# Layer-1 norm staging buffer, zero-fill of the expert output scratch, and Pool/PE ordering around the layer-1 QKV stage

A Trainium2 kernel in raw Bass, reviewed for correctness before it was run.

## The reference

~~~python
import jax, jax.numpy as jnp
from jax import lax
import numpy as np
D_MODEL = 1024
BATCH = 1
SEQ = 128
DEPTH = 2
DEC_BATCH = 1
DEC_SEQ = 512
PAST_LEN = 128
GRID_W = 64
N_MIXERS = 2
N_MLA_LAYERS = (DEPTH + 1) // 2
N_NAT_LAYERS = DEPTH // 2
MLA_HEADS = 16
MLA_NOPE_DIM = 64
MLA_ROPE_DIM = 32
MLA_V_DIM = 64
MLA_Q_LORA = 384
MLA_KV_LORA = 256
MLA_IN_DIM = MLA_Q_LORA + MLA_KV_LORA + MLA_ROPE_DIM
MLA_SCALE = (MLA_NOPE_DIM + MLA_ROPE_DIM) ** -0.5
ROPE_THETA = 10000.0
NAT_HEADS = 16
NAT_HEAD_DIM = D_MODEL // NAT_HEADS
NAT_SCALE = NAT_HEAD_DIM ** -0.5
WIN_H = 8
WIN_W = 16
Q_COLS = WIN_W
K_COLS = 2 * WIN_W
N_COL_BLOCKS = GRID_W // Q_COLS
N_EXPERTS = 16
N_GROUPS = 4
EXPERTS_PER_GROUP = N_EXPERTS // N_GROUPS
TOPK_GROUPS = 1
TOP_K = 2
D_EXPERT = 256
Q_BLOCK = 128
NORM_EPS = 1e-6
NEG_INF = -1e30
kernel_name = 'hybrid_mla_natten_grouped_moe_diffusion_step'
def rmsnorm(x, g):
    xf = x.astype(jnp.float32)
    xf = xf * lax.rsqrt(jnp.mean(xf * xf, axis=-1, keepdims=True) + NORM_EPS)
    return (xf * g.astype(jnp.float32)).astype(x.dtype)
def ada_modulation(cond, w, b):
    mod = jax.nn.silu(cond) @ w + b
    return [m[:, None, :] for m in jnp.split(mod, 6, axis=-1)]
def modulate(h, shift, scale):
    return h * (1.0 + scale) + shift
def axial_rope_angles(n_tokens):
    t = jnp.arange(n_tokens)
    row = (t // GRID_W).astype(jnp.float32)
    col = (t % GRID_W).astype(jnp.float32)
    n_freq = MLA_ROPE_DIM // 4
    inv_freq = ROPE_THETA ** (-jnp.arange(n_freq, dtype=jnp.float32) / n_freq)
    return row[:, None] * inv_freq, col[:, None] * inv_freq
def rotate_pairs(x, ang):
    x1, x2 = jnp.split(x, 2, axis=-1)
    cos = jnp.cos(ang).astype(x.dtype)
    sin = jnp.sin(ang).astype(x.dtype)
    return jnp.concatenate([x1 * cos - x2 * sin, x1 * sin + x2 * cos], axis=-1)
def apply_axial_rope(x, ang_row, ang_col):
    half = MLA_ROPE_DIM // 2
    return jnp.concatenate([rotate_pairs(x[..., :half], ang_row),
                            rotate_pairs(x[..., half:], ang_col)], axis=-1)
def blocked_attention(q, k, v, scale):
    B, S, H, Dk = q.shape
    nb = S // Q_BLOCK
    qb = jnp.moveaxis(q.reshape(B, nb, Q_BLOCK, H, Dk), 1, 0)
    def one_block(q_blk):
        s = jnp.einsum('bqhd,bkhd->bhqk', q_blk, k).astype(jnp.float32) * scale
        p = jax.nn.softmax(s, axis=-1).astype(v.dtype)
        return jnp.einsum('bhqk,bkhd->bqhd', p, v)
    out = lax.map(one_block, qb)
    return jnp.moveaxis(out, 0, 1).reshape(B, S, H, v.shape[-1])
def mla_compress(h, w_in, q_norm, w_uq, kv_norm):
    B, S, _ = h.shape
    lat = h @ w_in
    c_q = lat[..., :MLA_Q_LORA]
    c_kv = lat[..., MLA_Q_LORA:MLA_Q_LORA + MLA_KV_LORA]
    k_rope = lat[..., MLA_Q_LORA + MLA_KV_LORA:]
    q = (rmsnorm(c_q, q_norm) @ w_uq).reshape(B, S, MLA_HEADS, MLA_NOPE_DIM + MLA_ROPE_DIM)
    return q, rmsnorm(c_kv, kv_norm), k_rope
def mla_attend(q, c_kv, k_rope, w_ukv, w_o):
    B, S = q.shape[0], q.shape[1]
    T = c_kv.shape[1]
    kv = (c_kv @ w_ukv).reshape(B, T, MLA_HEADS, MLA_NOPE_DIM + MLA_V_DIM)
    k_nope, v = kv[..., :MLA_NOPE_DIM], kv[..., MLA_NOPE_DIM:]
    k = jnp.concatenate([k_nope, jnp.broadcast_to(k_rope[:, :, None, :], (B, T, MLA_HEADS, MLA_ROPE_DIM))], axis=-1)
    o = blocked_attention(q, k, v, MLA_SCALE)
    return o.reshape(B, S, MLA_HEADS * MLA_V_DIM) @ w_o
def nat_qkv(h, w_qkv):
    B, S, _ = h.shape
    q, k, v = jnp.split(h @ w_qkv, 3, axis=-1)
    shp = (B, S, NAT_HEADS, NAT_HEAD_DIM)
    return q.reshape(shp), k.reshape(shp), v.reshape(shp)
def neighbourhood_attention(q, k, v, k_ctx, v_ctx, rpb):
    B, S, H, Dh = q.shape
    rows = S // GRID_W
    kh = min(WIN_H, rows)
    r = np.arange(rows)
    row_idx = np.clip(r - kh // 2, 0, rows - kh)[:, None] + np.arange(kh)
    cb = np.arange(N_COL_BLOCKS)
    col_idx = np.clip(cb * Q_COLS - WIN_W // 2, 0, GRID_W - K_COLS)[:, None] + np.arange(K_COLS)
    q_col = cb[:, None] * Q_COLS + np.arange(Q_COLS)
    q_cs = np.clip(q_col - WIN_W // 2, 0, GRID_W - WIN_W)
    valid = (col_idx[:, None, :] >= q_cs[:, :, None]) & (col_idx[:, None, :] < q_cs[:, :, None] + WIN_W)
    d_row = row_idx - r[:, None] + (WIN_H - 1)
    d_col = np.clip(col_idx[:, None, :] - q_col[:, :, None] + (WIN_W - 1), 0, 2 * WIN_W - 2)
    bias = rpb.astype(jnp.float32)[:, d_row[:, None, None, :, None], d_col[None, :, :, None, :]]
    bias = jnp.where(valid[None, None, :, :, None, :], bias, NEG_INF)
    bias = bias.reshape(H, rows, N_COL_BLOCKS, Q_COLS, kh * K_COLS)
    qg = q.reshape(B, rows, N_COL_BLOCKS, Q_COLS, H, Dh)
    kg = k.reshape(B, rows, GRID_W, H, Dh)[:, row_idx][:, :, :, col_idx]
    vg = v.reshape(B, rows, GRID_W, H, Dh)[:, row_idx][:, :, :, col_idx]
    s_loc = jnp.einsum('brnqhd,brankhd->bhrnqak', qg, kg).astype(jnp.float32)
    s_loc = s_loc.reshape(B, H, rows, N_COL_BLOCKS, Q_COLS, kh * K_COLS) * NAT_SCALE + bias
    s_ctx = jnp.einsum('brnqhd,bchd->bhrnqc', qg, k_ctx).astype(jnp.float32) * NAT_SCALE
    p = jax.nn.softmax(jnp.concatenate([s_loc, s_ctx], axis=-1), axis=-1).astype(v.dtype)
    n_loc = kh * K_COLS
    p_loc = p[..., :n_loc].reshape(B, H, rows, N_COL_BLOCKS, Q_COLS, kh, K_COLS)
    p_ctx = p[..., n_loc:]
    o = (jnp.einsum('bhrnqak,brankhd->brnqhd', p_loc, vg)
         + jnp.einsum('bhrnqc,bchd->brnqhd', p_ctx, v_ctx))
    return o.reshape(B, S, H * Dh)
def grouped_moe(h, w_router, router_bias, w_gate, w_up, w_down):
    shp = h.shape
    t = h.reshape(-1, shp[-1])
    T = t.shape[0]
    scores = jax.nn.sigmoid((t @ w_router).astype(jnp.float32))
    biased = scores + router_bias.astype(jnp.float32)
    grp = biased.reshape(T, N_GROUPS, EXPERTS_PER_GROUP)
    group_score = jnp.sum(lax.top_k(grp, 2)[0], axis=-1)
    _, top_group = lax.top_k(group_score, TOPK_GROUPS)
    group_mask = jnp.sum(jax.nn.one_hot(top_group, N_GROUPS, dtype=jnp.float32), axis=1)
    expert_mask = jnp.repeat(group_mask, EXPERTS_PER_GROUP, axis=-1) > 0
    _, top_e = lax.top_k(jnp.where(expert_mask, biased, NEG_INF), TOP_K)
    w_sel = jnp.take_along_axis(scores, top_e, axis=-1)
    w_sel = w_sel / jnp.sum(w_sel, axis=-1, keepdims=True)
    gates = jnp.sum(jax.nn.one_hot(top_e, N_EXPERTS, dtype=jnp.float32) * w_sel[..., None], axis=1)
    act = jax.nn.silu(jnp.einsum('td,edf->tef', t, w_gate)) * jnp.einsum('td,edf->tef', t, w_up)
    act = act * gates.astype(act.dtype)[..., None]
    return jnp.einsum('tef,efd->td', act, w_down).reshape(shp)
def setup_inputs(seed: int = 0) -> dict:
    key = jax.random.key(seed)
    ks = jax.random.split(key, 27)
    nrm = jax.random.normal
    f32 = jnp.float32
    D = D_MODEL
    return {
        'x_prompt': nrm(ks[0], (BATCH, SEQ, D), f32),
        'x_sample': nrm(ks[1], (DEC_BATCH, DEC_SEQ, D), f32),
        'cache_mla_ckv': nrm(ks[2], (DEC_BATCH, N_MLA_LAYERS, PAST_LEN, MLA_KV_LORA), f32),
        'cache_mla_krope': nrm(ks[3], (DEC_BATCH, N_MLA_LAYERS, PAST_LEN, MLA_ROPE_DIM), f32),
        'cache_nat_k': nrm(ks[4], (DEC_BATCH, N_NAT_LAYERS, PAST_LEN, NAT_HEADS, NAT_HEAD_DIM), f32),
        'cache_nat_v': nrm(ks[5], (DEC_BATCH, N_NAT_LAYERS, PAST_LEN, NAT_HEADS, NAT_HEAD_DIM), f32),
        'c': nrm(ks[6], (DEC_BATCH, D), f32),
        'c_ctx': nrm(ks[7], (D,), f32),
        'w_ada': nrm(ks[8], (DEPTH, D, 6 * D), f32) * (0.5 * D ** -0.5),
        'b_ada': nrm(ks[9], (DEPTH, 6 * D), f32) * 0.02,
        'norm_mix': 1.0 + 0.02 * nrm(ks[10], (DEPTH, D), f32),
        'norm_ffn': 1.0 + 0.02 * nrm(ks[11], (DEPTH, D), f32),
        'norm_final': 1.0 + 0.02 * nrm(ks[12], (D,), f32),
        'mla_w_in': nrm(ks[13], (N_MLA_LAYERS, D, MLA_IN_DIM), f32) * D ** -0.5,
        'mla_q_norm': 1.0 + 0.02 * nrm(ks[14], (N_MLA_LAYERS, MLA_Q_LORA), f32),
        'mla_w_uq': nrm(ks[15], (N_MLA_LAYERS, MLA_Q_LORA, MLA_HEADS * (MLA_NOPE_DIM + MLA_ROPE_DIM)), f32) * MLA_Q_LORA ** -0.5,
        'mla_kv_norm': 1.0 + 0.02 * nrm(ks[16], (N_MLA_LAYERS, MLA_KV_LORA), f32),
        'mla_w_ukv': nrm(ks[17], (N_MLA_LAYERS, MLA_KV_LORA, MLA_HEADS * (MLA_NOPE_DIM + MLA_V_DIM)), f32) * MLA_KV_LORA ** -0.5,
        'mla_w_o': nrm(ks[18], (N_MLA_LAYERS, MLA_HEADS * MLA_V_DIM, D), f32) * (MLA_HEADS * MLA_V_DIM) ** -0.5,
        'nat_w_qkv': nrm(ks[19], (N_NAT_LAYERS, D, 3 * D), f32) * D ** -0.5,
        'nat_rpb': nrm(ks[20], (N_NAT_LAYERS, NAT_HEADS, 2 * WIN_H - 1, 2 * WIN_W - 1), f32) * 0.1,
        'nat_w_o': nrm(ks[21], (N_NAT_LAYERS, D, D), f32) * D ** -0.5,
        'w_router': nrm(ks[22], (D, N_EXPERTS), f32) * D ** -0.5,
        'router_bias': nrm(ks[23], (N_EXPERTS,), f32) * 0.01,
        'moe_w_gate': nrm(ks[24], (DEPTH, N_EXPERTS, D, D_EXPERT), f32) * D ** -0.5,
        'moe_w_up': nrm(ks[25], (DEPTH, N_EXPERTS, D, D_EXPERT), f32) * D ** -0.5,
        'moe_w_down': nrm(ks[26], (DEPTH, N_EXPERTS, D_EXPERT, D), f32) * D_EXPERT ** -0.5,
    }
def reference(x_prompt, x_sample, cache_mla_ckv, cache_mla_krope, cache_nat_k, cache_nat_v,
              c, c_ctx, w_ada, b_ada, norm_mix, norm_ffn, norm_final,
              mla_w_in, mla_q_norm, mla_w_uq, mla_kv_norm, mla_w_ukv, mla_w_o,
              nat_w_qkv, nat_rpb, nat_w_o, w_router, router_bias,
              moe_w_gate, moe_w_up, moe_w_down):
    B, S, D = x_prompt.shape
    n_lat = x_sample.shape[1]
    ang_row, ang_col = axial_rope_angles(n_lat)
    xc, xs = x_prompt, x_sample
    new_ckv, new_krope, new_k, new_v = [], [], [], []
    for layer in range(DEPTH):
        sh_a_c, sc_a_c, g_a_c, sh_f_c, sc_f_c, g_f_c = ada_modulation(c_ctx[None, :], w_ada[layer], b_ada[layer])
        sh_a_s, sc_a_s, g_a_s, sh_f_s, sc_f_s, g_f_s = ada_modulation(c, w_ada[layer], b_ada[layer])
        hc = modulate(rmsnorm(xc, norm_mix[layer]), sh_a_c, sc_a_c)
        hs = modulate(rmsnorm(xs, norm_mix[layer]), sh_a_s, sc_a_s)
        j = layer // N_MIXERS
        if layer % N_MIXERS == 0:
            q_c, ckv_c, kr_c = mla_compress(hc, mla_w_in[j], mla_q_norm[j], mla_w_uq[j], mla_kv_norm[j])
            out_c = mla_attend(q_c, ckv_c, kr_c, mla_w_ukv[j], mla_w_o[j])
            new_ckv.append(ckv_c)
            new_krope.append(kr_c)
            q_s, ckv_s, kr_s = mla_compress(hs, mla_w_in[j], mla_q_norm[j], mla_w_uq[j], mla_kv_norm[j])
            q_s = jnp.concatenate([q_s[..., :MLA_NOPE_DIM],
                                   apply_axial_rope(q_s[..., MLA_NOPE_DIM:], ang_row[:, None, :], ang_col[:, None, :])], axis=-1)
            kr_s = apply_axial_rope(kr_s, ang_row, ang_col)
            out_s = mla_attend(q_s,
                               jnp.concatenate([ckv_s, cache_mla_ckv[:, j]], axis=1),
                               jnp.concatenate([kr_s, cache_mla_krope[:, j]], axis=1),
                               mla_w_ukv[j], mla_w_o[j])
        else:
            q_c, k_c, v_c = nat_qkv(hc, nat_w_qkv[j])
            out_c = blocked_attention(q_c, k_c, v_c, NAT_SCALE).reshape(B, S, D) @ nat_w_o[j]
            new_k.append(k_c)
            new_v.append(v_c)
            q_s, k_s, v_s = nat_qkv(hs, nat_w_qkv[j])
            out_s = neighbourhood_attention(q_s, k_s, v_s, cache_nat_k[:, j], cache_nat_v[:, j], nat_rpb[j]) @ nat_w_o[j]
        xc = xc + g_a_c * out_c
        xs = xs + g_a_s * out_s
        hc = modulate(rmsnorm(xc, norm_ffn[layer]), sh_f_c, sc_f_c)
        hs = modulate(rmsnorm(xs, norm_ffn[layer]), sh_f_s, sc_f_s)
        xc = xc + g_f_c * grouped_moe(hc, w_router, router_bias, moe_w_gate[layer], moe_w_up[layer], moe_w_down[layer])
        xs = xs + g_f_s * grouped_moe(hs, w_router, router_bias, moe_w_gate[layer], moe_w_up[layer], moe_w_down[layer])
    y_prompt = rmsnorm(xc, norm_final)
    y_sample = rmsnorm(xs, norm_final)
    return (y_prompt, y_sample, jnp.stack(new_ckv, axis=1), jnp.stack(new_krope, axis=1),
            jnp.stack(new_k, axis=1), jnp.stack(new_v, axis=1))
_drawn_inputs = setup_inputs
def setup_inputs(seed=0):
    import zlib
    import numpy as np
    out = dict(_drawn_inputs(seed))
    spreads = {}
    factors = {'cache_mla_krope': 3.547,
     'norm_mix': 2.925,
     'norm_final': 8.266,
     'mla_q_norm': 6.083,
     'mla_kv_norm': 2.739,
     'nat_rpb': 6.993,
     'cache_nat_k': 8.0,
     'cache_nat_v': 8.0}
    for name, (base, spread) in spreads.items():
        noise = np.random.default_rng([zlib.crc32(name.encode()), seed]).standard_normal(out[name].shape)
        drawn = base * np.exp(spread * noise) if base else spread * noise
        out[name] = __import__('jax').numpy.asarray(drawn.astype(out[name].dtype))
    for name, factor in factors.items():
        out[name] = (out[name] * factor).astype(out[name].dtype)
    return out
~~~

## The kernel before

This version failed with a data race:

~~~text
RaceCondition: Single-core race (core 0)
WRITE(big) without proper synchronization with prior op READ(big) which is PE instruction #2387, but this WRITE is only synchronized with PE instructions through #2378.
Prior Instruction I-4051 :  PE Matmult wait:S[norm_hT_dve]>=15 out=[dt.float32@PS_set+1024:[[4096, 128], [1, 128]]] in=[dt.float32@const_set:[[1078, 128], [1, 128]], dt.float32@big_set+10368:[[20480, 128], [1, 128]]] start_tensor_calc=True stop_tensor_calc=True is_transpose=True tile_size=(128, 128) tile_position=(0, 0) 
Current Instruction I-6997 : ACT Activation wait:S[vproj_done]>=1 out=[dt.float32@big_set+10240:[[20480, 128], [1, 512]]] in=[dt.float32@PS_set+2048:[[4096, 128], [1, 512]], 0, 1, 0] func=ActivationFunctionType.Copy  update:S[vproj_taken_act]++1
~~~

Parts that the change does not touch are left out, as marked.

~~~python
from contextlib import ExitStack
import numpy as np
import concourse.bass as bass
from concourse import mybir
F32 = mybir.dt.float32
I32 = mybir.dt.int32
U32 = mybir.dt.uint32
ALU = mybir.AluOpType
ACT = mybir.ActivationFunctionType
AXX = mybir.AxisListType.X
P = 128
D = 1024
KD = D // P
NT = 5
CTX = 4
TOK = NT * P
DEPTH = 2
GRID_W, ROWS = 64, 8
H = 16
NOPE, ROPE, VD = 64, 32, 64
QD = NOPE + ROPE
QL, KVL = 384, 256
IN_DIM = QL + KVL + ROPE
MLA_SCALE = float(QD) ** -0.5
NAT_SCALE = 64.0 ** -0.5
E, G4, DE = 16, 4, 256
EPS = 1e-6
NEG = -1e30
LOCAL = 256
KEY0 = [0, 64, 192, 256]
VARIANT = [0, 1, 1, 2]
TOEP = 63
TSTART = [31, 23, 15]
TLEN = TOEP * 8
XTILES = 9
MAXT = E + XTILES
SLOTS = (MAXT + 1) * P
NH = 768
MZ = 1340
C_ID, C_TRI, C_ONE = 0, 128, 256
C_MASK = 384
C_COS, C_SIN = 896, 960
C_TOK = 1024
# ... lines 44 to 46 left out
C_EPS = 1073
C_EVEN = 1074
NCONST = 1078
# ... lines 50 to 74 left out
def build(nc, a, o):
    with ExitStack() as ctx:
        def sem(name):
            return ctx.enter_context(nc.semaphore(name))
        def sb(name, n, parts=P, dt=F32):
            return ctx.enter_context(nc.sbuf_tensor(name, [parts, n], dt))
        const = sb("const", NCONST)
        X = sb("resid", NT * D)
        W = sb("weights", 3 * 4096)
        HT = sb("ht", KD * TOK)
        R = sb("rows", 6 * D)
        BIG = sb("big", 20480)
# ... lines 87 to 91 left out
        latG = sb("latG", QL + KVL)
        st = sb("stats", 160)
        rt = sb("route", 1340 + 96)
        rti = sb("slot_of", 2 * NT, P, U32)
# ... lines 96 to 98 left out
        PS = ctx.enter_context(nc.psum_tensor("PS", [P, 8 * 512], F32))
# ... lines 100 to 102 left out
        tri = const[:, C_TRI:C_TRI + P]
        def x_(t):
            return X[:, t * D:(t + 1) * D]
        def row(i):
            return R[:, i * D:(i + 1) * D]
        def w_(slot, k, n):
            return W[:, slot * 4096:slot * 4096 + k * n].rearrange("p (k n) -> p k n", k=k)
        def big(off, n, k=None):
            assert off + n <= 20480
            v = BIG[:, off:off + n]
            return v if k is None else v.rearrange("p (k n) -> p k n", k=k)
        def bank(b, n=512, at=0):
            return PS[:, b * 512 + at:b * 512 + at + n]
        hT = HT[:, :].rearrange("p (k t) -> p k t", k=KD)
        OT = hT
        HB = [big(7296 + i * D, D) for i in range(NT)]
        tmpw = [big(13824 + i * 512, 512) for i in range(2)]
        lat = big(7680, NT * IN_DIM, NT)
        q = big(0, 7680, NT)
        kTh = [big(7680 + i * 768, 768) for i in range(4)]
        qTh = [big(10752 + i * 640, 640) for i in range(4)]
        mv = big(13824, 6144, 6)
        krw = big(19968, 192, 6)
        cqT = R[:, 0:1920].rearrange("p (k t) -> p k t", k=3)
        ckvT = R[:, 1920:3456].rearrange("p (k t) -> p k t", k=2)
        Pm = [[R[:, 3456 + (2 * i + j) * 640:3456 + (2 * i + j + 1) * 640] for j in range(2)] for i in range(2)]
        PTm = [R[:, 0:1280], rt[:, 0:1280]]
        ckc = R[:, 5376:5632]
        ropet = rt[:, 0:1024].rearrange("p (n h x i) -> p n h x i", n=4, h=H, x=2)
        qT = big(0, 5120, KD)
        kT = big(5120, 5120, KD)
        nv = big(10240, 5120, NT)
        nvs = big(15360, 3072, 3)
        kcr = big(15360, 1024)
        kout = big(16384, 1024)
        nvc = big(18432, 1024)
        kcT = big(19456, 1024, KD)
        biasb = [R[:, i * 1152:(i + 1) * 1152].rearrange("p (v k) -> p v k", v=3) for i in range(4)]
        Pn = [[W[:, 4096 + (2 * i + j) * 384:4096 + (2 * i + j + 1) * 384] for j in range(2)] for i in range(3)]
        PTn = [[W[:, 6400 + (2 * i + j) * 384:6400 + (2 * i + j + 1) * 384] for j in range(2)] for i in range(2)]
        gat = HB[0:2]
        gatT = big(11776, D, KD)
        sig = big(12800, DE)
        actv = big(13056, DE)
        actT = big(13312, DE, 2)
        yb = [big(13568 + i * D, D) for i in range(2)]
        cy = [[big(t * D, D), big(14592 + t * D, D)] for t in range(NT)]
        vecs = big(7000, P)
        toep = BIG[0:H, 12416:12416 + 2 * ROWS * TOEP * ROWS].rearrange("h (v r d a) -> h v r d a", v=2, r=ROWS, a=ROWS)
        rpbs = BIG[0:H, 4500:4500 + 31 * 15].rearrange("h (d r) -> h d r", r=15)
        rpbr = rpbs[:, ::-1, :]
        zero = big(3400, D)
        modD = nc.dram_tensor("modrows", [DEPTH, 2, 6 * D], F32).ap()
        toepD = nc.dram_tensor("toeplitz", [H, 2 * ROWS, TLEN], F32).ap()
        hD = [nc.dram_tensor(f"hrows{l}", [TOK, D], F32).ap() for l in range(DEPTH)]
        slotD = [nc.dram_tensor(f"slots{l}", [SLOTS, 2], F32).ap() for l in range(DEPTH)]
        yD = nc.dram_tensor("yrows", [MAXT * P, D], F32).ap()
        s_const, s_x, s_vec, s_par, s_ck = (sem(n) for n in ("const_in", "x_in", "vec_in", "gains_and_router_in", "mlacache_in"))
        s_yz, s_toep, s_toepd, s_rpb = (sem(n) for n in (
            "scratch_zeroed", "toep_built", "toep_stored", "rpb_in"))
        s_vt, s_vc, s_cond, s_sg = (sem(n) for n in ("vec_transposed", "vec_copied", "cond_ready", "cond_sigmoid"))
        s_dve, s_pool, s_act = sem("dve_chain"), sem("pool_chain"), sem("act_chain")
        NORMS = ("m0", "f0", "m1", "f1", "fin")
# ... lines 166 to 168 left out
        STORED = ("f0", "f1", "fin")
# ... lines 170 to 191 left out
        ORDER = (CTX, 0, 1, 2, 3)
        NW = H // 2 * NT
        QK = tuple(range(8, 16)) + tuple(range(8))
        ADA_QK = (0, 2, 5, 7)
        WIN = ((0, 0), (1, 0), (0, 1), (1, 1), (2, 0), (2, 1), (3, 0), (3, 1), (4, 0), (4, 1))
        RB = 6 * 512 + 256
# ... lines 198 to 215 left out
        LOADS = [[("ada", 0, j) for j in range(4)] + [("win", 0, 0), ("win", 0, 1), ("uq", 0, 0), ("uq", 0, 1), ("ukv", 0, 0)]
# ... lines 217 to 219 left out
        SLOTS_ = [[0, 1, 2, 0, 1, 2, 0, 1, 2] + [0, 1] * 4 + [0, 1] + [2] * 4,
# ... lines 221 to 249 left out
        def _(sp):
# ... lines 251 to 262 left out
            for n in range(len(LOADS[0])):
# ... lines 264 to 267 left out
                if n == 0:
                    for t in range(NT):
                        sp.dma_start(x_(t), a["x"][t * P:(t + 1) * P, :]).then_inc(s_x, 16)
            def bias_in_head(h):
                for v in range(3):
# ... lines 273 to 275 left out
            for l in range(DEPTH):
# ... lines 277 to 289 left out
                else:
                    sp.wait_ge(s_toepd, 16)
                    sp.wait_ge(x_rdy, upto("m1", NT) - NT)
                    for h in range(4):
                        bias_in_head(h)
# ... lines 295 to 327 left out
        def _(pool):
# ... lines 329 to 342 left out
            def add_shift(s):
                for t in range(NT):
                    pool.wait_ge(n_ha, upto(s, t + 1))
                    pool.tensor_tensor(HB[t][:, 0:NH], HB[t][:, 0:NH], row(2 + t // CTX)[:, 0:NH], ALU.add).then_inc(n_h, 1)
            link(pool.memset(adab[:, :], 0.0))
            pool.dma_start(rpbs.rearrange("h d r -> h (d r)"), a["rpb"]).then_inc(s_rpb, 16)
            link(pool.memset(zero, 0.0))
            pool.dma_start(latG[:, 0:QL], bass.AP(a["qnorm"].tensor, 0, [[0, P], [1, QL]])).then_inc(s_par, 16)
            pool.dma_start(latG[:, QL:QL + KVL], bass.AP(a["kvnorm"].tensor, 0, [[0, P], [1, KVL]])).then_inc(s_par, 16)
            pool.dma_start(rt[:, 1320:1320 + E], bass.AP(a["rbias"].tensor, 0, [[0, P], [1, E]])).then_inc(s_par, 16)
            pool.dma_start(wrt[:, :], a["wr"]).then_inc(s_par, 16)
            pool.dma_start(ckc, a["ckv"]).then_inc(s_ck, 16)
            def bias_in(i):
                for c in range(2):
                    pool.dma_start(adab[c::32, :].rearrange("g (x n) -> g x n", x=2),
                                   a["adab"][i // 12, i % 12, c].rearrange("(x g n) -> g x n", x=2, g=4)).then_inc(m_b, 16)
            def mod_rows(i):
                pool.wait_ge(m_cp, i + 1)
                for c in range(2):
                    pool.dma_start(modD[i // 12, c, i % 12 * 512:(i % 12 + 1) * 512].rearrange("(g n) -> g n", g=4), modrow[c::32, :]).then_inc(m_st, 16)
                if i < 23:
                    bias_in(i + 1 if i != 11 else 16)
            bias_in(4)
            pool.wait_ge(g_mm["win"], 1)
            for l in range(DEPTH):
                pool.dma_start(slotD[l].rearrange("(p n) c -> p (n c)", p=P), zero[:, 0:SLOTS * 2 // P]).then_inc(s_yz, 16)
            pool.wait_ge(s_toepd, 16)
            pool.dma_start(krw[:, 4, :], a["krope"]).then_inc(s_ck, 16)
            pool.wait_ge(g_ea["win"], 5)
            pool.wait_ge(g_ed["win"], 5)
            pool.dma_start(o["krope"], lat[:, CTX, QL + KVL:IN_DIM]).then_inc(s_out, 16)
            def rotate(src, dst, t, nh):
                cs, sn = (const[:, c + 16 * t:c + 16 * t + 16].rearrange("p (x i) -> p x i", x=2).unsqueeze(1).to_broadcast([P, nh, 2, 8])
                          for c in (C_COS, C_SIN))
                tm = [ropet[:, n, 0:nh] for n in range(4)]
                x1, x2 = src[:, :, :, 0, :], src[:, :, :, 1, :]
                link(pool.tensor_tensor(tm[0], x1, cs, ALU.mult))
                link(pool.tensor_tensor(tm[1], x2, sn, ALU.mult))
                link(pool.tensor_tensor(tm[2], x1, sn, ALU.mult))
                link(pool.tensor_tensor(tm[3], x2, cs, ALU.mult))
                link(pool.tensor_tensor(dst[:, :, :, 0, :], tm[0], tm[1], ALU.subtract))
                return pool.tensor_tensor(dst[:, :, :, 1, :], tm[2], tm[3], ALU.add)
# ... lines 385 to 399 left out
            for i in range(4, 12):
                mod_rows(i)
            def combine_gathers(l):
                for t in range(NT):
                    for c in range(2):
                        n = 2 * t + c
                        pool.indirect_dma_start(cy[t][c], None, yD, bass.IndirectOffsetOnAxis(ap=rti[:, n:n + 1], axis=0)).then_inc(c_in[t], 16)
                for t in range(2, NT):
                    pool.wait_ge(c_in[t], 32 * (l + 1))
                    pool.tensor_tensor(cy[t][0], cy[t][0], cy[t][1], ALU.add).then_inc(c_sum, 1)
            def attention_1():
                pool.wait_ge(x_rdy, upto("m1", NT) - NT)
                pool.dma_start(kcr, a["natk"]).then_inc(kc_in, 16)
                pool.dma_start(nvc, a["natv"]).then_inc(kc_in, 16)
                for i in range(4):
                    pool.memset(biasb[i][:, :, 0:P], 0.0).then_inc(b_ok, 1)
                def bias_masks(h):
                    pool.wait_ge(b_in[h % 4], 48 * (h // 4 + 1))
                    for n, v in enumerate((0, 2)):
                        mask = const[:, C_MASK + n * LOCAL:C_MASK + (n + 1) * LOCAL]
                        b = biasb[h % 4][:, v, P:]
                        pool.tensor_tensor(b, b, mask, ALU.add).then_inc(b_ok, 1)
                for i in range(16, 20):
                    mod_rows(i)
                pool.wait_ge(ko_ca, 1)
                pool.wait_ge(ko_cd, 1)
                pool.dma_start(o["k"], kout).then_inc(ko_out, 16)
                pool.wait_ge(ko_out, 16)
                for j in range(2):
                    pool.wait_ge(g_ea["vproj"], 5)
                    pool.wait_ge(g_ed["vproj"], 5)
                    cols = slice(j * 512, (j + 1) * 512)
                    for i in range(3):
                        pool.dma_start(nvs[0:64, i, cols], nv[64:128, i, cols]).then_inc(vs_in[j], 16)
                        pool.dma_start(nvs[64:128, i, cols], nv[0:64, i + 1, cols]).then_inc(vs_in[j], 16)
                pool.dma_start(o["v"], nv[:, CTX, :]).then_inc(s_out, 16)
                for h in range(4):
                    bias_masks(h)
                for i in range(20, 24):
                    mod_rows(i)
                for h in range(4, H):
                    bias_masks(h)
            pay = rt[:, 1290:1310]
            for l in range(DEPTH):
                if l == 1:
                    attention_1()
                s = f"f{l}"
                pool.wait_ge(a_pv, NW * (l + 1))
                pool.wait_ge(m_st, 32 * 8 * (l + 1))
                gates_in(f"m{l}", l, 16)
                rows_in(s, l, 24)
                add_shift(s)
                pool.wait_ge(x_rdy, upto(s, NT) - NT)
                gates_in(s, l, 40)
                pool.wait_ge(n_st, stored(s))
                pool.wait_ge(s_yz, 32)
                pool.wait_ge(rr_pos, l + 1)
                for t in range(NT):
                    for c in range(2):
                        n = 2 * t + c
                        pool.indirect_dma_start(slotD[l], bass.IndirectOffsetOnAxis(ap=rti[:, n:n + 1], axis=0),
                                                pay[:, 2 * n:2 * n + 2], None).then_inc(rr_sc, 16)
                pool.wait_ge(rr_sc, 160 * (l + 1))
                pool.wait_ge(rr_tab, l + 1)
                pairs = pool.value_load(rtx[0:1, 31:32], min_val=8, max_val=12)
                def tokens_in(rows, par):
                    pool.dma_start(info[:, 2 * par:2 * par + 2], slotD[l][rows, :]).then_inc(e_inf[l][par], 16)
                def gates_of(rows, par):
                    pool.dma_start(info[:, 4 + 2 * par:6 + 2 * par], slotD[l][rows, :]).then_inc(e_gt[l][par], 16)
                def rows_of(par):
                    pool.indirect_dma_start(gat[par], None, hD[l], bass.IndirectOffsetOnAxis(
# ... lines 471 to 500 left out
        def _(pe):
# ... lines 502 to 519 left out
            def mod_transpose(i):
                pe.wait_ge(m_cp, i + 1)
                if col_rank(i) >= 2:
                    pe.wait_ge(m_md, col_rank(i) - 1)
                transpose(PS[:, mod_at(i):mod_at(i) + P], modrow[:, :]).then_inc(m_tr, 1)
            def x_transposes(s, t):
                if s[0] == "f":
                    pe.wait_ge(n_h, hrow(s, t + 1))
                    pe.wait_ge(n_hd, hrow(s, t + 1))
                else:
                    pe.wait_ge(n_ha, upto(s, t + 1))
                if t >= 2:
                    pe.wait_ge(n_ta, hcol(s, t - 1))
                    pe.wait_ge(n_td, hcol(s, t - 1))
                for c in range(KD):
                    ins = transpose(bank(2 * (t % 2), P, c * P), HB[t][:, c * P:(c + 1) * P])
                ins.then_inc(n_tr, 1)
            def norm_transposes(s):
                for t in range(NT + 1):
                    if t < NT:
                        x_transposes(s, t)
                    if t >= 1:
                        pe.wait_ge(n_ta, hcol(s, t))
                        pe.wait_ge(n_td, hcol(s, t))
                        if t == 1:
                            pe.wait_ge(s_par, 64)
                        for k in range(KD):
                            ins = pe.matmul(bank(6, E, (t - 1) * E), hT[:, k, (t - 1) * P:t * P], wrt[:, k * E:(k + 1) * E],
                                            start=(k == 0), stop=(k == KD - 1))
                        ins.then_inc(rr_lg, 1)
            def gemm_unit(name, u, n, ks, lhs, rhs, done=None):
# ... lines 551 to 751 left out
            def routing(l):
                pe.wait_ge(rr_m, l + 1)
                M = rt[:, MZ:MZ + 96]
# ... lines 755 to 817 left out
            for u, (t, j) in enumerate(WIN):
                if u == 2:
                    wv.append(w_(w_wait(pe, "qkv", 0, 5), KD, 512))
                pe.wait_ge(n_ta, hcol("m1", t + 1))
                pe.wait_ge(n_td, hcol("m1", t + 1))
                v_unit(u)
                if u < 3:
# ... lines 825 to 834 left out
            for n, u in enumerate(QK):
# ... lines 836 to 840 left out
                if n >= 2:
                    pe.wait_ge(qk_ea if n % 2 == 0 else qk_ed, n // 2)
                b = (2, 0)[n % 2]
                m = u % 4
# ... lines 845 to 853 left out
                if n == 8:
                    pe.wait_ge(qk_ea, 4)
                    pe.wait_ge(qk_ed, 4)
                    for c in range(KD):
                        ins = transpose(bank(4, P, c * P), kT[:, c, 512:640])
# ... lines 859 to 890 left out
                t = ORDER[i]
                pe.wait_ge(a_pa, NW + w + 1)
                pe.wait_ge(a_pd, NW + w + 1)
                pe.wait_ge(a_o, NW + w)
                rinv_rows(1, w)
                cols = slice(t * P, (t + 1) * P) if i else slice(0, P)
                vals = [[nv[:, 0], nv[:, 1], nvc], [nvs[:, 0], nvs[:, 1], nvc], [nvs[:, 1], nvs[:, 2], nvc],
                        [nv[:, 2], nv[:, 3], nvc], [nv[:, 4]]][t]
                for c, v in enumerate(vals):
                    for par in range(2):
                        h = 2 * p + par
                        ins = pe.matmul(PS[64 * par:64 * par + 64, 7 * 512 + cols.start:7 * 512 + cols.stop],
                                        v[:, h * VD:(h + 1) * VD], PTn[w % 2][par][:, c * P:(c + 1) * P],
                                        start=(c == 0), stop=(c == len(vals) - 1))
                ins.then_inc(a_pv, 1)
            pe.wait_ge(ko_ca, 1)
            pe.wait_ge(ko_cd, 1)
            pe.wait_ge(g_ea["vproj"], 5)
            pe.wait_ge(g_ed["vproj"], 5)
            for w in range(NW + 3):
                if w < NW:
                    nat_scores(w)
                if w == 3:
                    pe.wait_ge(vs_in[0], 96)
                    pe.wait_ge(vs_in[1], 96)
                if 2 <= w < NW + 2:
                    nat_pT(w - 2)
                if w >= 3:
                    nat_pv(w - 3)
            out_projection(1)
            norm_transposes("f1")
            routing(1)
            moe(1)
        @block.scalar
        def _(act):
            chain = [0]
            def link(ins):
                chain[0] += 1
                ins.then_inc(s_act, 1)
                act.wait_ge(s_act, chain[0])
            def rms(s, t):
                i = NORMS.index(s)
                ss, sd = (st[:, n + 5 * i:n + 5 * i + 5] for n in (0, 25))
                link(act.activation(HB[t], x_(t), ACT.Square, accum_out=ss[:, t:t + 1]))
                act.activation(sd[:, t:t + 1], ss[:, t:t + 1], ACT.Sqrt, scale=1.0 / D, bias=const[:, C_EPS:C_EPS + 1]).then_inc(n_sd, 1)
            def scaled(s, t):
                act.wait_ge(n_rs, upto(s, t + 1))
                at = 50 + 5 * NORMS.index(s) + t
                act.activation(HB[t], x_(t), ACT.Copy, scale=st[:, at:at + 1]).then_inc(n_ha, 1)
            def norm(s):
                lag = NT if s[0] == "f" and s != "fin" else 2
                for t in range(NT + lag):
                    if t < NT:
                        act.wait_ge(x_rdy, upto(s, t + 1) - NT)
                        rms(s, t)
                    if t >= lag:
                        v = t - lag
                        rows = slice(v * P, (v + 1) * P)
                        if s == "fin":
                            act.wait_ge(n_ha, upto(s, v + 1))
                            act.dma_start(o["y"][rows, :], HB[v]).then_inc(n_st, 16)
                            continue
                        act.wait_ge(n_tr, upto(s, v + 1))
                        act.activation(hT[:, 0:4, rows], bank(2 * (v % 2)).rearrange("p (c n) -> p c n", c=4), ACT.Copy).then_inc(n_ta, 1)
                        if s[0] == "f":
                            act.dma_start(hD[int(s[1])][rows, :], HB[v]).then_inc(n_st, 16)
                if s == "fin":
                    act.wait_ge(n_st, stored(s))
            act.wait_ge(s_vc, 1)
            act.activation(st[:, 144:160], vecT[:, 0:16], ACT.Sigmoid).then_inc(s_sg, 1)
            act.wait_ge(s_const, 16)
            act.wait_ge(s_x, 16 * NT)
            for t in range(NT + 2):
# ... lines 964 to 966 left out
                if t >= 2:
                    v = t - 2
                    act.wait_ge(n_tr, v + 1)
                    act.activation(hT[:, 0:4, v * P:(v + 1) * P], bank(2 * (v % 2)).rearrange("p (c n) -> p c n", c=4), ACT.Copy).then_inc(n_ta, 1)
            act.wait_ge(n_ta, NT)
            act.wait_ge(m_md, 4)
            for c0, c1 in ((0, 256), (256, 512), (512, 640)):
                for k in range(4):
                    c = c0 // 512
                    h = hT[:, k, c0:c1]
                    ins = act.activation(h, h, ACT.Identity, scale=mod[:, 1, c, k:k + 1], bias=mod[:, 0, c, k:k + 1])
                ins.then_inc(n_ta, 1)
            junk = R[:, 5632:5632 + QL]
            def lat_out(u):
                act.wait_ge(g_mm["win"], u + 1)
                t, j = WIN[u]
                act.activation(lat[:, t, j * 336:(j + 1) * 336], bank(4, 336), ACT.Copy).then_inc(g_ea["win"], 1)
            def lat_rms(t):
                act.wait_ge(g_ea["win"], (2, 2, 3, 4, 5)[t])
                act.wait_ge(g_ed["win"], (1, 2, 3, 4, 5)[t])
                at = 80 + 2 * t
                link(act.activation(junk, lat[:, t, 0:QL], ACT.Square, scale=QL ** -0.5, accum_out=st[:, at:at + 1]))
                link(act.activation(junk[:, 0:KVL], lat[:, t, QL:QL + KVL], ACT.Square, scale=KVL ** -0.5, accum_out=st[:, at + 1:at + 2]))
                act.activation(st[:, at + 10:at + 12], st[:, at:at + 2], ACT.Sqrt, bias=const[:, C_EPS:C_EPS + 1]).then_inc(l_sd, 1)
            def cq_out(t):
                n = t if t < CTX else 5
                act.wait_ge(l_tr, n + 1)
                act.activation(cqT[:, :, t * P:(t + 1) * P], bank(2 * (n % 2), QL).rearrange("p (c n) -> p c n", c=3), ACT.Copy).then_inc(l_ta, 1)
            def q_store(u):
                act.wait_ge(g_mm["uq"], u + 1)
                n, t = divmod(u, NT)
                act.activation(q[:, t, n * 384:(n + 1) * 384], bank(4, 384), ACT.Copy, scale=MLA_SCALE).then_inc(g_ea["uq"], 1)
            lat_out(0)
            lat_out(2)
            lat_rms(0)
            lat_out(4)
            lat_rms(1)
            cq_out(0)
            lat_out(6)
            lat_rms(2)
            cq_out(1)
            lat_out(8)
            lat_rms(3)
            cq_out(2)
            lat_rms(4)
            cq_out(3)
            act.wait_ge(s_yz, 32)
            q_store(0)
            q_store(2)
            cq_out(4)
            for u in range(4, 14, 2):
                q_store(u)
            act.wait_ge(l_qr, 1)
            act.wait_ge(k_rc, 2)
            for i in (0, 2):
                act.activation(kTh[i][NOPE:QD, :], PS[0:ROPE, 0:768], ACT.Copy).then_inc(k_rc, 1)
            for u in range(14, 20, 2):
                q_store(u)
            act.wait_ge(s_toepd, 16)
            for u in range(0, 12, 2):
                act.wait_ge(g_mm["uq"], 20 + u + 1)
                kt, n = divmod(u, 2)
                act.activation(mv[:, kt, n * 512:(n + 1) * 512], bank(4), ACT.Copy).then_inc(g_ea["uq"], 1)
            def k_half(p):
                act.wait_ge(k_mm, p + 1)
                act.activation(kTh[2 * p % 4][0:NOPE, :], PS[0:NOPE, 4 * 512:4 * 512 + 768], ACT.Copy).then_inc(k_ea, 1)
            def q_out(h):
                act.wait_ge(q_mm, h + 1)
                act.activation(qTh[h % 4][0:QD, :], PS[0:QD, 4 * 512:4 * 512 + 640], ACT.Copy).then_inc(q_ea, 1)
            def exp(l, w, par, dst, src, sign):
                g = NW * l + w
# ... lines 1038 to 1040 left out
                at = 2 * (w % 2) + par
                act.activation(dst, src, ACT.Exp, scale=sign, bias=st[:, 100 + at:101 + at], accum_out=st[:, 104 + at:105 + at]).then_inc(a_ex, 1)
            def pT_out(l, w, dst, n):
                g = NW * l + w
                act.wait_ge(a_pt, 2 * g + 1)
                if w >= 2:
                    act.wait_ge(a_pv, g - 1)
                act.activation(dst[:, 0:n], bank(4, n), ACT.Copy).then_inc(a_pa, 1)
            def o_out(l, w):
                p, i = divmod(w, NT)
                t = ORDER[i]
                act.wait_ge(a_pv, NW * l + w + 1)
                act.activation(OT[:, p, t * P:(t + 1) * P], bank(7, P, t * P if i else 0), ACT.Copy).then_inc(a_oc, 1)
            k_half(0)
            q_out(0)
# ... lines 1056 to 1078 left out
            def moe(l):
                def rows_T(ready):
                    act.wait_ge(e_tr[l], ready)
                    act.activation(gatT[:, 0:4, :], bank(3).rearrange("p (c n) -> p c n", c=4), ACT.Copy).then_inc(e_ta[l], 1)
                def sigmoid(ready, free):
                    act.wait_ge(e_gu[l], ready)
# ... lines 1085 to 1087 left out
                def y_out(ready, par, free, rows):
                    act.wait_ge(e_dn[l], ready)
                    act.wait_ge(e_ys[l][par], free)
                    act.activation(yb[par][:, 0:512], bank(1), ACT.Copy).then_inc(e_ya[l], 1)
                    act.wait_ge(e_ya[l], ready + 1)
                    act.wait_ge(e_yd[l], ready + 1)
                    act.dma_start(yD[rows, :], yb[par]).then_inc(e_ys[l][par], 16)
                act.nop().then_inc(e_ya[l], 1)
                for p in range(2):
# ... lines 1097 to 1111 left out
            def v_out(u):
                act.wait_ge(g_mm["vproj"], u + 1)
                t, j = WIN[u]
                act.activation(nv[:, t, j * 512:(j + 1) * 512], bank(4), ACT.Copy).then_inc(g_ea["vproj"], 1)
            for t in range(NT + 1):
                if t < NT:
                    act.wait_ge(x_rdy, upto("m1", t + 1) - NT)
                    rms("m1", t)
                    scaled("m1", t)
                if t >= 1:
                    v = t - 1
                    act.wait_ge(n_tr, upto("m1", v + 1))
                    for k in range(4):
                        ins = act.activation(hT[:, k, v * P:(v + 1) * P], bank(2 * (v % 2), P, k * P), ACT.Identity,
# ... lines 1126 to 1131 left out
            act.wait_ge(kc_tr, 1)
            act.activation(kcT[:, 0:4, :], bank(0).rearrange("p (c n) -> p c n", c=4), ACT.Copy).then_inc(kc_ta, 1)
            for n in range(0, 16, 2):
                act.wait_ge(qk_mm, n + 1)
                u = QK[n]
                dst = qT[:, u, :] if u < 8 else kT[:, u - 8, :]
                act.activation(dst, bank(2, 640), ACT.Copy, scale=-NAT_SCALE if u < 8 else 1.0).then_inc(qk_ea, 1)
                if n == 8:
                    act.wait_ge(ko_tr, 1)
                    act.activation(kout[:, 0:512], bank(4), ACT.Copy).then_inc(ko_ca, 1)
            for w in range(NW + 3):
                if w < NW:
# ... lines 1144 to 1161 left out
        def _(dve):
# ... lines 1163 to 1174 left out
            def norm(s, x_tile):
# ... lines 1176 to 1179 left out
                for t in range(NT + lag):
                    if t < NT:
# ... lines 1182 to 1191 left out
                        dve.scalar_tensor_tensor(out=HB[t], in0=x_(t), scalar=rs[:, t:t + 1], in1=row(t // CTX if s != "fin" else 0),
                                                 op0=ALU.mult, op1=ALU.mult).then_inc(n_ha, 1)
                        if s != "fin":
                            dve.wait_ge(n_ha, upto(s, t + 1))
                            tt(HB[t][:, NH:], HB[t][:, NH:], row(2 + t // CTX)[:, NH:], ALU.add).then_inc(n_hd, 1)
                    if t >= lag and s != "fin":
                        v = t - lag
# ... lines 1199 to 1239 left out
            tt(condT[:, :].rearrange("p (k c) -> p c k", c=2), vecT[:, 0:16].rearrange("p (c k) -> p c k", c=2),
               st[:, 144:160].rearrange("p (c k) -> p c k", c=2), ALU.mult).then_inc(s_cond, 1)
            dve.wait_ge(s_rpb, 16)
            link(dve.memset(toep, -NEG))
# ... lines 1244 to 1271 left out
            def lat_norm(t):
                at = 90 + 2 * t
                dve.wait_ge(l_sd, t + 1)
                dve.reciprocal(st[:, at:at + 2], st[:, at:at + 2]).then_inc(l_rs, 1)
                dve.wait_ge(l_rs, t + 1)
                if t == 0:
                    dve.wait_ge(s_par, 64)
                dve.wait_ge(g_ea["win"], (2, 2, 3, 4, 5)[t])
                for (c0, c1), i in (((0, QL), at), ((QL, QL + KVL), at + 1)):
                    dve.scalar_tensor_tensor(out=lat[:, t, c0:c1], in0=lat[:, t, c0:c1], scalar=st[:, i:i + 1],
                                             in1=latG[:, c0:c1], op0=ALU.mult, op1=ALU.mult).then_inc(l_n, 1)
            def ckv_out(n):
# ... lines 1284 to 1288 left out
                dve.tensor_scalar(q[:, t, n * 384:(n + 1) * 384], bank(5, 384), MLA_SCALE, None, ALU.mult).then_inc(g_ed["uq"], 1)
            lat_out(1)
            lat_out(3)
            lat_norm(0)
            lat_out(5)
            lat_norm(1)
            ckv_out(0)
            lat_out(7)
            lat_norm(2)
            ckv_out(1)
            lat_out(9)
            lat_norm(3)
            ckv_out(2)
            lat_norm(4)
            ckv_out(3)
            dve.wait_ge(s_yz, 32)
            q_store(1)
            ckv_out(4)
            ckv_out(5)
            for u in range(3, 15, 2):
                q_store(u)
            dve.wait_ge(l_qr, 1)
            dve.wait_ge(l_tr, 7)
            for i in (1, 3):
                dve.tensor_copy(kTh[i][NOPE:QD, :], PS[0:ROPE, 0:768]).then_inc(k_rc, 1)
            for u in range(15, 20, 2):
                q_store(u)
            dve.wait_ge(s_toepd, 16)
            for u in range(1, 12, 2):
                dve.wait_ge(g_mm["uq"], 20 + u + 1)
                kt, n = divmod(u, 2)
# ... lines 1320 to 1323 left out
            def rinv(l, w):
# ... lines 1325 to 1328 left out
                at = 2 * (w % 2)
                dve.reciprocal(st[:, 108 + at:110 + at], st[:, 104 + at:106 + at]).then_inc(a_ri, 1)
            def pT_out(l, w, dst, src):
                g = NW * l + w
# ... lines 1333 to 1343 left out
            for w in range(NW + 2):
                p, i = divmod(w, NT)
                if w < NW:
# ... lines 1347 to 1351 left out
                    for par in range(2):
# ... lines 1353 to 1355 left out
                        at = 100 + 2 * (w % 2) + par
                        dve.tensor_reduce(st[:, at:at + 1], bank(2 * par, n), AXX, ALU.max, negate=True).then_inc(a_mx, 1)
                if 1 <= w <= NW:
                    n = 768 if (w - 1) % NT else P
# ... lines 1360 to 1506 left out
            def combine(l):
                dve.wait_ge(r_g, 32 * (2 * l + 2))
                def x_tile(t):
# ... lines 1510 to 1515 left out
                    link(tt(y0, y0, row(4 + t // CTX), ALU.mult))
                    tt(x_(t), x_(t), y0, ALU.add).then_inc(x_rdy, 1)
                return x_tile
            out_projection(0)
# ... lines 1520 to 1527 left out
            for t in range(NT + 1):
# ... lines 1529 to 1532 left out
                if t >= 1:
                    v = t - 1
                    dve.wait_ge(n_tr, upto("m1", v + 1))
                    for k in range(4, 8):
                        ins = dve.tensor_scalar(hT[:, k, v * P:(v + 1) * P], bank(2 * (v % 2) + 1, P, (k - 4) * P),
# ... lines 1538 to 1545 left out
            for n in range(16):
                if n % 2:
                    u = QK[n]
                    dve.wait_ge(qk_mm, n + 1)
                    if u < 8:
                        dve.tensor_scalar(qT[:, u, :], bank(0, 640), -NAT_SCALE, None, ALU.mult).then_inc(qk_ed, 1)
                    else:
                        dve.tensor_copy(kT[:, u - 8, :], bank(0, 640)).then_inc(qk_ed, 1)
                if n in ADA_QK:
                    ada_rows(20 + ADA_QK.index(n))
# ... lines 1556 to 1558 left out
            for w in range(NW + 3):
                if w < NW:
                    p, i = divmod(w, NT)
                    t = ORDER[i]
                    for par in range(2):
# ... lines 1564 to 1569 left out
                        if t < CTX:
# ... lines 1571 to 1576 left out
                            dve.tensor_tensor_reduce(out=Pn[w % 3][par].rearrange("p (k a) -> p k a", a=ROWS),
                                                     in0=bank(2 * (w % 2) + par, 384).rearrange("p (k a) -> p k a", a=ROWS), in1=bias,
                                                     scale=1.0, scalar=-3 * NEG, op0=ALU.add, op1=ALU.min, accum_out=neg).then_inc(a_mx, 1)
                        else:
                            dve.tensor_reduce(neg, bank(2 * (w % 2) + par, P), AXX, ALU.min).then_inc(a_mx, 1)
# ... lines 1582 to 1592 left out
def kernel(**inputs):
# ... lines 1594 to 1635 left out
    ins = {n[3:]: nc.dram_tensor(n, v.shape, F32, kind="ExternalInput").ap() for n, v in arrays.items()}
    outs = {n: nc.dram_tensor(f"out_{n}", s, F32, kind="ExternalOutput").ap() for n, s in (
# ... lines 1638 to 1645 left out
~~~

## The change

The layer-1 mixing norm gets its own staging tiles, `HM`, placed in the space that K will fill later, so that V projections can be written while later token tiles are still being normalised and transposed. The expert output scratch `yD` gets its optional tiles zeroed at start, counted on the existing `s_yz` semaphore. Pool stores all eight remaining layer-1 modulation rows before it turns to the K and V outputs and the bias masks. PE waits for every Q/K evacuation before the layer-1 attention begins.

~~~diff
--- before.py
+++ after.py
@@ -115,8 +115,9 @@
             return PS[:, b * 512 + at:b * 512 + at + n]
         hT = HT[:, :].rearrange("p (k t) -> p k t", k=KD)
         OT = hT
         HB = [big(7296 + i * D, D) for i in range(NT)]
+        HM = [big(5120 + i * D, D) for i in range(NT)]
         tmpw = [big(13824 + i * 512, 512) for i in range(2)]
         lat = big(7680, NT * IN_DIM, NT)
         q = big(0, 7680, NT)
         kTh = [big(7680 + i * 768, 768) for i in range(4)]
@@ -365,8 +366,10 @@
             bias_in(4)
             pool.wait_ge(g_mm["win"], 1)
             for l in range(DEPTH):
                 pool.dma_start(slotD[l].rearrange("(p n) c -> p (n c)", p=P), zero[:, 0:SLOTS * 2 // P]).then_inc(s_yz, 16)
+            for k in range(E + 1, MAXT):
+                pool.dma_start(yD[k * P:(k + 1) * P, :], zero).then_inc(s_yz, 16)
             pool.wait_ge(s_toepd, 16)
             pool.dma_start(krw[:, 4, :], a["krope"]).then_inc(s_ck, 16)
             pool.wait_ge(g_ea["win"], 5)
             pool.wait_ge(g_ed["win"], 5)
@@ -418,9 +421,9 @@
                     for n, v in enumerate((0, 2)):
                         mask = const[:, C_MASK + n * LOCAL:C_MASK + (n + 1) * LOCAL]
                         b = biasb[h % 4][:, v, P:]
                         pool.tensor_tensor(b, b, mask, ALU.add).then_inc(b_ok, 1)
-                for i in range(16, 20):
+                for i in range(16, 24):
                     mod_rows(i)
                 pool.wait_ge(ko_ca, 1)
                 pool.wait_ge(ko_cd, 1)
                 pool.dma_start(o["k"], kout).then_inc(ko_out, 16)
@@ -432,13 +435,9 @@
                     for i in range(3):
                         pool.dma_start(nvs[0:64, i, cols], nv[64:128, i, cols]).then_inc(vs_in[j], 16)
                         pool.dma_start(nvs[64:128, i, cols], nv[0:64, i + 1, cols]).then_inc(vs_in[j], 16)
                 pool.dma_start(o["v"], nv[:, CTX, :]).then_inc(s_out, 16)
-                for h in range(4):
-                    bias_masks(h)
-                for i in range(20, 24):
-                    mod_rows(i)
-                for h in range(4, H):
+                for h in range(H):
                     bias_masks(h)
             pay = rt[:, 1290:1310]
             for l in range(DEPTH):
                 if l == 1:
@@ -451,9 +450,9 @@
                 add_shift(s)
                 pool.wait_ge(x_rdy, upto(s, NT) - NT)
                 gates_in(s, l, 40)
                 pool.wait_ge(n_st, stored(s))
-                pool.wait_ge(s_yz, 32)
+                pool.wait_ge(s_yz, 16 * (2 + XTILES - 1))
                 pool.wait_ge(rr_pos, l + 1)
                 for t in range(NT):
                     for c in range(2):
                         n = 2 * t + c
@@ -531,9 +530,9 @@
                 if t >= 2:
                     pe.wait_ge(n_ta, hcol(s, t - 1))
                     pe.wait_ge(n_td, hcol(s, t - 1))
                 for c in range(KD):
-                    ins = transpose(bank(2 * (t % 2), P, c * P), HB[t][:, c * P:(c + 1) * P])
+                    ins = transpose(bank(2 * (t % 2), P, c * P), (HM if s == "m1" else HB)[t][:, c * P:(c + 1) * P])
                 ins.then_inc(n_tr, 1)
             def norm_transposes(s):
                 for t in range(NT + 1):
                     if t < NT:
@@ -902,8 +901,10 @@
                         ins = pe.matmul(PS[64 * par:64 * par + 64, 7 * 512 + cols.start:7 * 512 + cols.stop],
                                         v[:, h * VD:(h + 1) * VD], PTn[w % 2][par][:, c * P:(c + 1) * P],
                                         start=(c == 0), stop=(c == len(vals) - 1))
                 ins.then_inc(a_pv, 1)
+            pe.wait_ge(qk_ea, 8)
+            pe.wait_ge(qk_ed, 8)
             pe.wait_ge(ko_ca, 1)
             pe.wait_ge(ko_cd, 1)
             pe.wait_ge(g_ea["vproj"], 5)
             pe.wait_ge(g_ed["vproj"], 5)
@@ -930,14 +931,14 @@
                 act.wait_ge(s_act, chain[0])
             def rms(s, t):
                 i = NORMS.index(s)
                 ss, sd = (st[:, n + 5 * i:n + 5 * i + 5] for n in (0, 25))
-                link(act.activation(HB[t], x_(t), ACT.Square, accum_out=ss[:, t:t + 1]))
+                link(act.activation((HM if s == "m1" else HB)[t], x_(t), ACT.Square, accum_out=ss[:, t:t + 1]))
                 act.activation(sd[:, t:t + 1], ss[:, t:t + 1], ACT.Sqrt, scale=1.0 / D, bias=const[:, C_EPS:C_EPS + 1]).then_inc(n_sd, 1)
             def scaled(s, t):
                 act.wait_ge(n_rs, upto(s, t + 1))
                 at = 50 + 5 * NORMS.index(s) + t
-                act.activation(HB[t], x_(t), ACT.Copy, scale=st[:, at:at + 1]).then_inc(n_ha, 1)
+                act.activation((HM if s == "m1" else HB)[t], x_(t), ACT.Copy, scale=st[:, at:at + 1]).then_inc(n_ha, 1)
             def norm(s):
                 lag = NT if s[0] == "f" and s != "fin" else 2
                 for t in range(NT + lag):
                     if t < NT:
@@ -1009,9 +1010,9 @@
             lat_rms(3)
             cq_out(2)
             lat_rms(4)
             cq_out(3)
-            act.wait_ge(s_yz, 32)
+            act.wait_ge(s_yz, 16 * (2 + XTILES - 1))
             q_store(0)
             q_store(2)
             cq_out(4)
             for u in range(4, 14, 2):
@@ -1300,9 +1301,9 @@
             lat_norm(3)
             ckv_out(2)
             lat_norm(4)
             ckv_out(3)
-            dve.wait_ge(s_yz, 32)
+            dve.wait_ge(s_yz, 16 * (2 + XTILES - 1))
             q_store(1)
             ckv_out(4)
             ckv_out(5)
             for u in range(3, 15, 2):
~~~

## The check

The check is the build for the chip, then a run in the instruction-level simulator with its race detector on. The run must end, and the outputs must be finite and agree with the reference within bounds. The ways it can end:

A. it passes
B. a data race: two accesses to the same memory (SBUF, PSUM or DRAM) that nothing orders, a PSUM bank conflict among them
C. a semaphore race: a wait that different increments can meet, or an increment or clear that is not ordered with a wait and can change what the wait sees
D. deadlock or hang: instructions wait on each other for ever, whether the build finds the cycle, the simulator stops, or the run times out
E. NaN or inf turns up in an output or on the way
F. wrong values: finite, but they differ from the reference by more than the check allows
G. a read of memory that was never written or still holds another tile's data, or an access out of bounds
H. the build refuses the kernel: no space, an operand or instruction that the hardware rules do not allow, or a check of the builder such as low-precision accumulation
I. the chip stops the program with an error

## The review, before the run

**The reported race.** `nv` starts at 10240. The old `HB[3]` covered 10368..11392, so `v_out(0)` wrote where PE still had to transpose tile 3. `HM[i]` starts at 5120 + 1024*i, so the five tiles cover 5120..10240 and end exactly where `nv` begins. The two ACT writers (`rms`, `scaled`) and the PE reader (`x_transposes`) all switch on `s == "m1"`. The visible DVE code for m1 reads PSUM banks and does not read the staging tile.

**New overlaps of HM.**
- `kT` occupies the same 5120..10240. Its writers wait on `qk_mm`. The Q/K matmuls follow every m1 transpose on PE, because they read all 640 columns of `hT`. Safe.
- Layer-0 combine is still running for later tiles when `HM[0]` is written. It uses `cy[t][0]` at 0..5120 and `cy[t][1]` from 14592. The boundary at 5120 is exact. Safe.
- `gat` (7296..9344) and the f0 `HB` tiles finish before `x_rdy`, as the old placement already required.
- 5120..7296 is new ground. Its last earlier user is layer-0 `q`, consumed by PE long before. Safe.

**yD zeroing.** `range(E + 1, MAXT)` is 17..24, eight DMAs. With the two `slotD` fills that makes ten, or 160, and `16 * (2 + XTILES - 1)` is 160. Waiting for the full total is sound: the Trainium skill's "DMA: Bandwidth & Descriptors" says only the full count means the data has landed.
- `zero` is 3400..4424, inside `q`. ACT and DVE both wait for 160 before their first `q_store`.
- ACT's wait also orders its later `yD` stores after the zeroing. Pool's wait covers the gathers.
- `pairs` is 8..12. Reading the expert loop as 2*pairs+1 tiles, tiles 0..16 are always written, which matches the start at 17.

**Pool order.** `mod_rows(i)` waits `m_cp >= i+1` and then loads the bias for i+1. DVE calls `ada_rows(20..23)` at n = 0, 2, 5, 7.
- In the old order Pool waited for `ko_ca` (n = 8) before `mod_rows(20)`. DVE at n = 2 would have needed bias 21, which is a cycle.
- The new order stores rows 16..23 first. Nothing needed to reach n = 7 depends on `kout`, `nvs` or the masks, so the cycle is gone.
- `m_st` still totals 512 by layer 1.

**PE waits.** Even n gives eight `qk_ea` and odd n gives eight `qk_ed`, so both waits of 8 can be met. They order `qT`/`kT` and PSUM banks 0..3 before the first scores. They also place `ada_rows(23)` before attention uses bank 7.

**Other checks.**
- `vs_in[j]` receives six DMAs, 96, as waited. `nvs` overwrites `kcr` and `kout` only after `ko_out`, and `ko_ca` follows the `kcr` evacuation on ACT.
- The `vals` lists match `KEY0` 0, 64, 192, 256.
- `biasb` memsets wait for the combine that reads rows 4 and 5.
- The new code adds no PSUM write and no new dtype. The fill DMA has matching [128, 1024] sides.

**Least trusted place.** `pool.dma_start(o["v"], nv[:, CTX, :])` reads 14336..15360 and increments `s_out`, with no visible wait on it. `tmpw[1]` (14336..14848) and `yb` (13568..15616) overlap those bytes later in layer 1. Unless `out_projection(1)` or a Pool helper waits on `s_out`, or something else orders the store before those writes, that is a race. The equivalent `o["krope"]` read of `lat` in layer 0 evidently got through, so something orders that one, but the lines are not shown.

The layer-1 weight slot rotation and the SP bias loads are also out of sight. The earlier run stopped before exercising them in full, so a residual race or deadlock there remains possible.

Every changed count and overlap closes.

Chances: A 55%, B 18%, C 3%, D 9%, E 3%, F 7%, G 3%, H 1%, I 1%.

Forecast: A

## The result

The version passed the check. It also gave the right result on a Trainium2 chip.

## Why

The earlier version failed on one overlap. Its report pairs a PE transpose reading `big_set+10368` with an ACT copy writing 512 columns at `big_set+10240`. `HB[3]` starts at 7296 + 3*1024 = 10368, and `nv` starts at 10240, so that write is `v_out(0)` landing on tile 3, whose transposes nothing orders before it. The wait `vproj_done>=1` orders the copy only after an earlier PE instruction.

**The new staging space.** `HM = [big(5120 + i * D, D) for i in range(NT)]` covers 5120..10240. The lower edge touches `cy[4][0]`, which ends at 5120, and the upper edge touches `nv`. Both neighbours can be live while m1 runs: ACT starts tile t after `x_rdy` for that tile only, and V copies start before the last transposes. A base higher by any amount would put `HM[4]` into `nv`. A lower base would put `HM[0]` into `cy[4][0]`. All three printed users were switched: `rms`, `scaled` and `x_transposes`. Had `scaled` alone stayed on `HB`, PE would have transposed the squares that `rms` leaves in `HM`.

**HM against `kT`.** `QK` begins with units 8 to 15, so the first Q/K evacuation writes `kT` at 5120, over `HM[0]`. It waits on `qk_mm`. Each unit yields 640 token columns, as `bank(2, 640)` and `bank(0, 640)` show, so its matmuls need all five tiles of `hT` and follow every transpose.

**The fills.** `range(E + 1, MAXT)` is 17 to 24, eight DMAs. With two slot fills that is ten, or 160, and every changed wait asks for `16 * (2 + XTILES - 1)` = 160. `zero` is 3400..4424. `q_store(2)` writes token tile 2 at 3072..3456, so it overlaps the fill source. Had the ACT and DVE waits stayed at 32, that store could have run while fills still read `zero`. The Trainium skill's "DMA: Bandwidth & Descriptors" says that only a full count shows that all data has landed. ACT passes its wait long before its first `yD` store, and Pool waits for 160 before the gathers.

**Pool order.** Pool now stores rows 16 to 23 before `pool.wait_ge(ko_ca, 1)`. DVE calls `ada_rows(23)` at n = 7, while `ko_ca` comes from ACT at n = 8. In the old code order, Pool's `ko_ca` wait stood before `mod_rows(20)`, which loads the bias for row 21. DVE's `ada_rows(21)` stands at n = 2, and PE's n = 8 trip waits for `pe.wait_ge(qk_ed, 4)`, whose fourth increment DVE gives at n = 7. If `ada_rows(21)` waits for its bias, Pool would wait for ACT, ACT for PE, PE for DVE and DVE for Pool. The body of `ada_rows` is not printed and the old run stopped at the race, so this deadlock was not run.

**PE before attention.** In the Q/K loop the last waits reach 7 (`n // 2` at n = 14 and 15). The new `pe.wait_ge(qk_ea, 8)` and `pe.wait_ge(qk_ed, 8)` cover the two final evacuations. The n = 15 result lies in banks 0 and 1, which DVE reads as the first window's scores. Whether another wait already protected these banks is not shown, and removing the new pair was not run.

**What stays open.** The `o["v"]` store reads 14336..15360, which `tmpw[1]` and `yb` reuse later. The race detector reported nothing, but the line that orders it is not among those printed. How many expert tiles run for a given `pairs` is not printed either, so the claim that tiles 0 to 16 are always written is not shown; the passing run can speak only for its own routing.

## On a chip

This version also gave the right result on a Trainium2 chip, so what remains open is other timings and other routings of tokens to experts (not run). The Trainium skill's "PSUM — Partial Sum Buffer" says that a bank collision raises an error and can corrupt data, so the hand-placed waits that separate PE from ACT and DVE on each bank must hold under every timing.

## The review in hindsight

The forecast was right. The deciding step was "the five tiles cover 5120..10240 and end exactly where `nv` begins", together with the count "that makes ten, or 160". Those two settle the reported race and the new fills from printed lines.

Two statements were firmer than the printed code allows. "DVE at n = 2 would have needed bias 21, which is a cycle" assumes a wait inside `ada_rows`, whose body is left out; it should have been marked as conditional. The statement "tiles 0..16 are always written" rests on a guessed loop form, though the review did say that it was a reading.

The place named as least trusted, the `o["v"]` store, raised no fault in the run. The review was right to leave it as a doubt, since the ordering line is out of sight.

## What to carry to other kernels

When a buffer is moved to cure a race, compute both ends of its new range against everything live at that time, and check that every writer and reader was switched. When DMAs are added to a semaphore that is already waited on, revisit every wait on it that the new DMAs can run ahead of, those that guard the older DMAs included: increments of the new DMAs can meet a smaller count early, and only the full count shows that all have landed. When one engine's queue is reordered, walk each wait back to its producer and check that the producer needs nothing queued behind that wait.
